# A change to a kernel

A Trainium2 kernel in raw Bass. Each change is traced through the code before it is run; then its result is given, and at the end why.

## The inputs

From the reference program:

~~~python
D_MODEL = 1024
BATCH = 1
SEQ = 256
DEPTH = 2
DEC_BATCH = 1
DEC_SEQ = 512
PAST_LEN = 128
N_MIXERS = 2
D_FF = 2816
FFN_RESIDUAL_WEIGHT = 0.5
CONV_WIDTH = 31
CONV_HALF = CONV_WIDTH // 2
N_HEADS = 8
QK_NOPE_DIM = 128
QK_ROPE_DIM = 64
V_HEAD_DIM = 128
Q_LORA_RANK = 384
KV_LORA_RANK = 256
ROPE_THETA = 10000.0
Q_BLOCK = 128
NORM_EPS = 1e-6
kernel_name = 'hybrid_conformer_mla_encoder'
_drawn_inputs = setup_inputs
def setup_inputs(seed: int = 0) -> dict:
    key = jax.random.key(seed)
    ks = iter(jax.random.split(key, 64))
    def w(shape, fan_in):
        return jax.random.normal(next(ks), shape, jnp.float32) * fan_in ** -0.5
    def g(n):
        return 1.0 + 0.01 * jax.random.normal(next(ks), (n,), jnp.float32)
    def b(n):
        return 0.01 * jax.random.normal(next(ks), (n,), jnp.float32)
    p = {}
    p['x_prompt'] = jax.random.normal(next(ks), (BATCH, SEQ, D_MODEL), jnp.float32)
    p['x_sample'] = jax.random.normal(next(ks), (DEC_BATCH, DEC_SEQ, D_MODEL), jnp.float32)
    def add_ffn(prefix):
        p[prefix + '_pre_g'] = g(D_MODEL)
        p[prefix + '_w_gate'] = w((D_MODEL, D_FF), D_MODEL)
        p[prefix + '_w_up'] = w((D_MODEL, D_FF), D_MODEL)
        p[prefix + '_w_down'] = w((D_FF, D_MODEL), D_FF)
        p[prefix + '_post_g'] = g(D_MODEL)
    add_ffn('l0_ffn1')
    p['l0_mix_pre_g'] = g(D_MODEL)
    p['l0_conv_w_pw1'] = w((D_MODEL, 2 * D_MODEL), D_MODEL)
    p['l0_conv_b_pw1'] = b(2 * D_MODEL)
    p['l0_conv_w_dw'] = w((CONV_WIDTH, D_MODEL), CONV_WIDTH)
    p['l0_conv_b_dw'] = b(D_MODEL)
    p['l0_conv_ln_g'] = g(D_MODEL)
    p['l0_conv_ln_b'] = b(D_MODEL)
    p['l0_conv_w_pw2'] = w((D_MODEL, D_MODEL), D_MODEL)
    p['l0_conv_b_pw2'] = b(D_MODEL)
    p['l0_mix_post_g'] = g(D_MODEL)
    add_ffn('l0_ffn2')
    add_ffn('l1_ffn1')
    p['l1_mix_pre_g'] = g(D_MODEL)
    p['l1_mla_w_dq'] = w((D_MODEL, Q_LORA_RANK), D_MODEL)
    p['l1_mla_q_norm_g'] = g(Q_LORA_RANK)
    p['l1_mla_w_uq'] = w((Q_LORA_RANK, N_HEADS * (QK_NOPE_DIM + QK_ROPE_DIM)), Q_LORA_RANK)
    p['l1_mla_w_dkv'] = w((D_MODEL, KV_LORA_RANK + QK_ROPE_DIM), D_MODEL)
    p['l1_mla_kv_norm_g'] = g(KV_LORA_RANK)
    p['l1_mla_w_uk'] = w((KV_LORA_RANK, N_HEADS * QK_NOPE_DIM), KV_LORA_RANK)
    p['l1_mla_w_uv'] = w((KV_LORA_RANK, N_HEADS * V_HEAD_DIM), KV_LORA_RANK)
    p['l1_mla_w_o'] = w((N_HEADS * V_HEAD_DIM, D_MODEL), N_HEADS * V_HEAD_DIM)
    p['l1_mix_post_g'] = g(D_MODEL)
    add_ffn('l1_ffn2')
    return p
def setup_inputs(seed=0):
    import zlib
    import numpy as np
    out = dict(_drawn_inputs(seed))
    spreads = {}
    factors = {'l0_ffn1_pre_g': 7.749,
     'l0_ffn1_post_g': 8.0,
     'l0_mix_pre_g': 7.321,
     'l0_conv_b_pw1': 4.33,
     'l0_conv_ln_g': 5.233,
     'l0_conv_ln_b': 4.063,
     'l0_mix_post_g': 7.168,
     'l0_ffn2_pre_g': 8.0,
     'l0_ffn2_post_g': 8.0,
     'l1_ffn1_pre_g': 8.0,
     'l1_ffn1_post_g': 8.0,
     'l1_mix_pre_g': 8.0,
     'l1_mla_q_norm_g': 8.0,
     'l1_mla_kv_norm_g': 8.0,
     'l1_mix_post_g': 64.0,
     'l1_ffn2_pre_g': 64.0,
     'l1_ffn2_post_g': 64.0,
     'l0_conv_b_dw': 4.219,
     'l0_conv_b_pw2': 3.575}
    for name, (base, spread) in spreads.items():
        noise = np.random.default_rng([zlib.crc32(name.encode()), seed]).standard_normal(out[name].shape)
        drawn = base * np.exp(spread * noise) if base else spread * noise
        out[name] = __import__('jax').numpy.asarray(drawn.astype(out[name].dtype))
    for name, factor in factors.items():
        out[name] = (out[name] * factor).astype(out[name].dtype)
    return out
~~~

## The kernel

This version passes the check below. Parts that the changes do not touch are left out, as marked.

~~~python
from contextlib import ExitStack
import concourse.bass as bass
from concourse import mybir
F32 = mybir.dt.float32
F32R = mybir.dt.float32r
I32 = mybir.dt.int32
ALU = mybir.AluOpType
ACT = mybir.ActivationFunctionType
AX_X = mybir.AxisListType.X
P = 128
D_MODEL = 1024
KT = D_MODEL // P
D_FF = 2816
PROMPT, SAMPLE = 256, 512
TOK = PROMPT + SAMPLE
TILES = TOK // P
HALF = TOK // 2
WIDE = 512
# ... lines 19 to 26 stand in the diff
PE_TAPS = (0, 4, 4, 4, 5, 6, 8, 11)
POOL_TAPS = (9, 9, 9, 9, 8, 8, 8, 7)
DVE_TAPS = [TAPS - p - g for p, g in zip(PE_TAPS, POOL_TAPS)]
CHAINED = [sum(DVE_TAPS[:c]) for c in range(9)]
PRODUCTS = [sum(POOL_TAPS[:c]) for c in range(9)]
POOLED = [sum(g - 1 for g in POOL_TAPS[:c]) for c in range(9)]
PAD = TAPS // 2
SEG = PROMPT + 2 * PAD
PADDED = SEG + SAMPLE + 2 * PAD
CONV_OUT = PADDED - 2 * PAD
PART = CONV_OUT // 2
CIN_SLOTS = 4
HEADS = 8
NOPE, ROPE, VDIM = 128, 64, 128
Q_RANK, KV_RANK = 384, 256
QT, KVT = Q_RANK // P, KV_RANK // P
LAT = QT + KVT + 1
KV_COLS = KV_RANK + ROPE
PAIRS = HEADS // 2
SCALE = float(NOPE + ROPE) ** -0.5
KEYS = SAMPLE // P
QK = 6 * HEADS
SEED = float(0x5F3759DF - (1 << 31))
ROOT_GAIN = 1024.0 / 27.0
def square_scale(count, factor=1.0):
    return ROOT_GAIN / factor / float(count) ** 0.5
def root_eps(factor=1.0):
    return EPS * (ROOT_GAIN / factor) ** 2
def factor(b):
    return 0.5 if SUBS[b] == "ffn" else 1.0
RING = 8
MLA_SLOTS = (0, 1, 2, 3, 4, 5, 6, 7, 0, 1, 2, 3, 0, 1, 2, 3, 0, 1, 2, 4, 5, 6, 7)
DQ, LATENT_W = 0, 4
# ... lines 60 to 68 stand in the diff
                UNIT[name] = len(SLOT)
                SLOT.append(slots[i])
                LOADED.append(i < loaded)
            free[turn % 2] = [slots[i] for i in after]
            return turn + 1
# ... lines 74 to 79 stand in the diff
        else:
            for c0, n in FFN_BLOCKS:
                for c in range(c0, c0 + n, 2):
                    if c < PLAIN:
                        turn = group([("column", b, c + k, g) for k in range(2) for g in range(2)])
                    else:
                        for g in range(2):
                            SUM_NO[len(SLOT)] = len(SUM_NO)
                            turn = group([("pair", b, c, g, k) for k in range(4)], 2, (0, 2, 3, 1))
                turn = group([("row", b, c, h) for h in range(2) for c in range(c0, c0 + n, 2)], 4,
                             (0, 1, 2, 3) if n == 4 else (2, 3, 0, 1))
place_units()
UNITS = len(SLOT)
LOADS = [sum(SLOT[i] == SLOT[u] and LOADED[i] for i in range(u + 1)) for u in range(UNITS)]
WHERE = [sum(LOADED[:u]) for u in range(UNITS)]
TASKS = []
for _u in range(UNITS):
    TASKS += ([("sums", _u)] if _u in SUM_NO else []) + [("split", _u)]
def blocks(b):
    return FFN_BLOCKS if SUBS[b] == "ffn" else ROW_BLOCKS
def column_unit(b, c):
    return UNIT0[b] + 2 * c if SUBS[b] == "conv" else UNIT["column", b, c, 0]
def row_unit(b, c, h=0):
    if SUBS[b] == "ffn":
        return UNIT["row", b, c // 2 * 2, h]
    return UNIT0[b] + (2 * KT if SUBS[b] == "conv" else 15) + c
VEC = {}
_col = 0
for _name, _n in (("b_pw1", 2 * KT), ("b_dw", KT), ("ln_g", KT), ("ln_b", KT), ("w_dw", KT * TAPS)):
    VEC[_name] = _col
    _col += _n
VECS = _col
PRE_ROW, POST_ROW, PW2_ROW, Q_ROW, KV_ROW, ROWS = 0, 6, 12, 13, 14, 15
PRODUCTS7 = (("A11", "B11"), ("S2", "T2"), ("A12", "B21"), ("S3", "T3"), ("S1", "T1"), ("A22", "T4"), ("S4", "B22"))
PAIR_UNIT = {"B11": (0, 0), "B21": (0, 1), "T3": (1, 0), "B22": (1, 1), "T1": (2, 0), "T2": (2, 1), "T4": (3, 0)}
PAIR_BANKS = ((0, 1, 2), (3, 6, 7))
# ... lines 116 to 122 stand in the diff
    return LAST_BANKS[j] if last else 4 + j % 2
def turn_bank(t):
    return {2: 2, 4: 4}.get(t, 6)
Q_KEYS = [(0, PROMPT) if t < 2 else (PROMPT, SAMPLE) for t in range(TILES)]
class Plan:
    def __init__(self):
        self.steps = []
        self.q = {}
        self.d = {}
        self.pairs = {}
        self.lat, self.lat_turn = {}, {}
        self.up_start, self.up_end, self.out_start, self.out_end = [], [], [], []
        self.freed = {}
        self.clock = 0.0
        self.free_at = {}
        self.task = 0
    @property
    def split(self):
        return TASKS[self.task][1] if self.task < len(TASKS) else UNITS
    def add(self, us, *step):
        self.steps.append(step)
        self.clock += us
    def free(self, unit, *event):
        self.freed[unit] = event
        self.free_at[unit] = self.clock
    def weights(self, ahead=7.0, until=None):
        while self.task < len(TASKS):
            kind, u = TASKS[self.task]
            if until is not None and u > until:
                break
            if until is None:
                first = max([i for i in SUM_NO if i <= u], default=-9)
                need = range(u, u + 4) if kind == "sums" else (() if u < first + 4 else (u,))
                if any(before(i) is not None and (before(i) not in self.free_at or self.clock < self.free_at[before(i)]
                                                  + (ahead if LOADED[i] else 0.0)) for i in need):
                    break
            self.add(0.0, kind, u)
            self.task += 1
            if until is None:
                break
def before(u):
    return max((i for i in range(u) if SLOT[i] == SLOT[u]), default=None)
def plan():
    s = Plan()
    def up(b, c, half, middle=()):
        q = s.q[b, c, half]
        s.weights(until=column_unit(b, c) + 1)
        for part in range(2):
            s.add(4.15, "up", b, c, half, part, q)
            for step in middle if part == 0 else ():
                s.add(0, *step)
            if part == 1 and half == 1:
                for g in range(2):
                    s.free(column_unit(b, c) + g, "up", q + 1)
            s.weights()
    def number_ups(b, order):
        for c, half in order:
            s.q[b, c, half] = len(s.q)
    def down(b, n, t, h, j):
        c0, nc = blocks(b)[n]
        d = len(s.d)
        s.d[b, n, t, h] = d
        ffn, last = SUBS[b] == "ffn", n == len(blocks(b)) - 1
        s.weights(until=row_unit(b, c0 + nc - 1, 1 if last else h))
        s.add(0.68 * nc, "down", b, n, t, h, j, d)
        if t == TILES - 1 and ffn:
            for c in range(c0, c0 + nc, 2):
                s.free(row_unit(b, c, h), "out", d + 1)
        elif t == TILES - 1 and h == 1:
            for c in range(c0, c0 + nc):
                s.free(row_unit(b, c), "out", d + 1)
        s.weights()
    def products(b, c, g):
        m, u = len(s.pairs), UNIT["pair", b, c, g, 0]
        s.pairs[b, c, g] = m
# ... lines 198 to 203 stand in the diff
            if (c, g, i) == (CHUNKS - 2, 1, 3):
                s.add(0, "reload", b)
            s.weights()
    def last_down(b):
        n = len(blocks(b)) - 1
        more = b + 1 < len(SUBS)
        for t in range(TILES + 1):
            if more and t >= 2:
                s.add(0, "x_square", b + 1, t - 2)
            if t >= 1:
                s.add(0, "gain", b, t - 1)
            for h in range(2):
                if t < TILES:
                    down(b, n, t, h, 2 * t + h)
                if more and t == TILES - 1 and h == 0:
                    turn(b + 1, 2)
            if t < TILES:
                s.add(0, "square", b, t)
            if more and t >= 2:
                s.add(0, "norms", b, t - 1)
            elif t >= 1:
                s.add(0, "post", b, t - 1)
            if more and t in (3, 4):
                turn(b + 1, t - 3)
    def turn(b, t):
        s.add(0.9, "turn", b, t)
# ... lines 230 to 236 stand in the diff
            nonlocal pool
            before_ = s.split
            s.weights(**until)
            pool = max(pool, s.clock if s.split > before_ else 0) + 2.4 * (s.split - before_)
        def pool_until(clock):
            nonlocal pool
            while pool < clock and at_p[0] < inputs[0]:
                c, k = at_p
                s.add(0, "product", c, k)
                pool += 1.9 if k > 0 else 0.9
                at_p[1] += 1
                if at_p[1] == POOL_TAPS[c]:
                    added[c] = pool
                    at_p[:] = c + 1, 0
        def dve_until(clock):
            nonlocal dve
            while dve < clock and at_d[0] < inputs[0] and at_d[0] in tapped:
                c, j = at_d
                if j == 0:
                    dve = max(dve, tapped[c])
                if j < DVE_TAPS[c]:
                    s.add(0, "chain", c, j)
                    dve += 1.1
                    at_d[1] += 1
                else:
                    pool_until(dve)
                    if c not in added:
                        pool_until(1e9 if dve + 1.9 > clock else pool + 1e-9)
                        if c not in added:
                            dve = min(pool, clock)
                            continue
                    dve = max(dve, added[c]) + 1.3
                    s.add(0, "convolved", c)
                    at_d[:] = c + 1, 0
            dve = max(dve, clock)
        def item(c, half):
            nonlocal dve
            up(b, c, half)
            pool_until(s.clock)
            dve_until(s.clock + 0.7)
            s.add(0, "glu", b, c, half, s.q[b, c, half])
            dve += 0.7
            if half == 1:
                inputs[0] = c + 1
            splits()
        def taps(c):
# ... lines 283 to 297 stand in the diff
        while at_d[0] < KT:
            pool_until(dve + 4)
            dve_until(dve + 2)
    def opening(b, order):
        for i, (c, half) in enumerate(order):
# ... lines 303 to 321 stand in the diff
        s.out_start.append(len(s.d))
        s.up_start.append(len(s.q))
        if b == 0:
            for t in range(4):
                s.add(0, "enter", t)
                if t < 3:
                    s.add(0, "pre", 0, t)
                if t == 2:
                    s.weights(until=1)
                if t >= 1:
                    turn(0, t - 1)
            s.weights(until=2)
        if kind == "ffn":
            first = [(c, half) for half in range(2) for c in range(PLAIN)]
            number_ups(b, first)
            opening(b, first)
            for n, (c0, nc) in enumerate(FFN_BLOCKS):
                for c in range(max(c0, PLAIN), c0 + nc, 2):
                    for g in range(2):
                        products(b, c, g)
                if n < len(FFN_BLOCKS) - 1:
# ... lines 343 to 356 stand in the diff
                s.add(0.9, "stats", t)
            s.add(0.9, "back", 0)
            s.add(0.9, "back", 1)
            s.add(0.9, "stats", 3)
            for t in range(TILES):
                for h in range(2):
                    down(b, 0, t, h, 2 * t + h)
                if t + 2 < TILES:
                    s.add(0.9, "back", t + 2)
                if t + 4 < TILES:
                    s.add(0.9, "stats", t + 4)
            last_down(b)
        else:
            q_parts = iter(range(TILES))
            kv_parts = iter(range(TILES))
            def lat_turn(which, t):
                s.lat_turn[which, t] = len(s.lat_turn)
                s.add(0.35, "lat_turn", which, t)
            def latent(which):
                t = next(q_parts if which == "q" else kv_parts)
                s.lat[which, t] = len(s.lat)
                s.add(4.15 if which == "q" else 3.5, "latent", which, t, s.lat[which, t])
                if (which, t) == ("q", 5):
                    for i in range(3):
                        s.free(UNIT0[b] + i, "latent", s.lat["q", 5] + 1)
                s.weights()
            latent("q")
            turn(b, 3)
            s.add(0, "pre", b, 5)
            latent("q")
            turn(b, 4)
            latent("q")
            turn(b, 5)
            latent("q")
            latent("kv")
            latent("q")
            latent("kv")
            lat_turn("q", 0)
            lat_turn("kv", 0)
            latent("q")
            for t in range(1, 5):
                latent("kv")
                lat_turn("q", t)
                if t < 4:
                    lat_turn("kv", t)
            lat_turn("q", 5)
            for t in range(4, 6):
                lat_turn("kv", t)
            for t in range(TILES):
                s.add(2.0, "rope_q", t)
                if t >= 1:
                    s.add(0.45, "rope_turn", t - 1)
                if t == 1:
                    s.weights(until=UNIT0[b] + KV_UNIT[0])
                if t in (2, 4):
                    s.add(1.6, "proj", 0, (t - 2) // 2)
            s.add(0.45, "rope_turn", 5)
            for i in range(2, 6):
                s.add(1.0, "proj", 0, i)
            for n in range(QK + 2):
                h, i = n // 6, n % 6
                if n < QK:
                    s.add(1.1, "score", n)
                    if h + 1 < HEADS:
                        s.add(1.2, "proj", h + 1, i)
                        p = (h + 1) // 2
                        if (h + 1) % 2 == 1:
                            if i == 1:
                                s.free(UNIT0[b] + QN_UNIT[p], "proj", 6 * (h + 1) + 2)
                            if i == 5:
                                s.free(UNIT0[b] + KV_UNIT[p], "proj", 6 * (h + 1) + 6)
                if 1 <= n <= QK:
                    s.add(0, "divide", n - 1)
                if n >= 2:
                    s.add(0.4, "probs_turn", n - 2)
                if n >= 5 and n % 2 == 1:
                    s.add(0.6, "value", (n - 5) // 2)
                s.weights()
            s.add(0.6, "value", QK // 2 - 1)
            for i in range(4, 8):
                s.free(UNIT0[b] + i, "attention", QK // 2)
# ... lines 438 to 446 left out
def trunk(nc, x_in, weights, vectors, rows, rope_in, ident_in, y_out, x_kept):
    work = plan()
    with ExitStack() as ctx:
# ... lines 450 to 465 left out
        w_hi = sbuf("w_hi", [P, RING, D_MODEL], F32R)
        w_stage = sbuf("w_stage", [P, RING, D_MODEL])
        w_lo = over("w_lo", [P, RING, D_MODEL], spot["w_stage"], F32R)
# ... lines 469 to 490 left out
        assert room >= block_bytes + 3 * HALF * 4, room
# ... lines 492 to 494 left out
        tap_w = over("tap_w", [P, 2, max(PE_TAPS), P], spare + (2 * CONV_OUT * 4 + 31) // 32 * 32)
# ... lines 496 to 510 left out
        assert room >= max(2 * CONV_OUT * 4 + 2 * max(PE_TAPS) * P * 4 + 32, 4 * D_MODEL * 4,
# ... lines 512 to 516 left out
        w_loaded = [sem(f"w_loaded{s}") for s in range(RING)]
# ... lines 518 to 562 left out
        def sum_parts(b, i, part):
            def block(n, j):
                return (sums[n][:, j] if isinstance(n, int) else
                        xn[:, j, 4 * (int(n[1]) - 1):4 * int(n[1]), cols(2 - int(n[0]))]).bitcast(F32)
            one, op, two = {1: ("21", ALU.add, "22"), 2: (1, ALU.subtract, "11"), 3: ("11", ALU.subtract, "21"),
                            4: ("12", ALU.subtract, 2)}[i]
            hi, lo = raw_sums[i][:, 0], raw_sums[i][:, 1]
            if part == "h":
                return lo, block(one, 0), block(two, 0), op
            if part == "l":
                return hi, block(one, 1), block(two, 1), op
            if part == "s":
                return lo, lo, hi, ALU.add
            return sums[i][:, 1], lo, sums[i][:, 0].bitcast(F32), ALU.subtract
        def sum_group(u):
            return next((i for i in range(u - 3, u + 1) if i in SUM_NO), None)
        def unit_columns(u):
            return WIDE if sum_group(u) == u - 3 else D_MODEL
        def hid_chunk(c):
            return c - max(s for s, _ in FFN_BLOCKS if s <= c)
        def wait_free(engine, u):
            if before(u) is None:
                return
            what, n = work.freed[before(u)]
            if what == "up":
                engine.wait_ge(up_full, n)
            elif what == "out":
                engine.wait_ge(out_full, n)
            elif what == "pair":
                engine.wait_ge(pair_full, n)
            elif what == "latent":
                engine.wait_ge(lat_full, n)
            elif what == "proj":
                engine.wait_ge(proj_full, n)
            else:
                engine.wait_ge(pv_full, n)
        def qr(h, i, rows_, cols_):
            return xn[rows_, i, h + 1, cols_] if h + 1 < HEADS else qr7[i][rows_, cols_]
        def own_rows(h):
            return slice(h % 2 * ROPE, (h % 2 + 1) * ROPE)
        def rope_places(t):
            def places(i):
                even = [(xn[0:ROPE, i, 1:8:2, toks(t)], (0, 4))]
                odd = [(xn[ROPE:P, i, 2:7:2, toks(t)], (0, 3)), (qr7[i][ROPE:P, toks(t)].rearrange(
                    "p (a n) -> p a n", a=1), (3, 1))]
                return even, odd
            return tuple(zip(places(0), places(1)))
        def turned_pairs(t, e, p0, n):
            return ps[e * ROPE:(e + 1) * ROPE, 6 + t % 2, p0 * P:(p0 + n) * P].rearrange("p (a n) -> p a n", a=n)
        def tap_in(c, j):
            return cin[:, c % CIN_SLOTS, j:j + CONV_OUT]
        def halves(t):
            return t.rearrange("p (a n) -> p a n", a=2)
        def taps_sum(c, own=False):
            base = 0 if own else 4 + 2 * (c % 2)
            return ps[:, base:base + 2, 0:PART]
        LN_BANKS = (0, 2, 6)
        block = ctx.enter_context(nc.Block())
        @block.sync
        def _(sp):
            def row(to, n, loaded):
                sp.dma_start(to, rows[n:n + 1, :].broadcast_to([P, D_MODEL])).then_inc(loaded, 16)
            def load(u):
                sp.dma_start(w_stage[:, SLOT[u], :], weights[WHERE[u]]).then_inc(w_loaded[SLOT[u]], 16)
            def load_x(t):
                sp.dma_start(x[:, t, :], x_in[toks(t), :]).then_inc(x_loaded[t], 16)
            load_x(0)
            row(g_pre[:, :], PRE_ROW, pre_loaded)
            sp.dma_start(ident[:, :], ident_in).then_inc(ident_loaded, 16)
            load_x(1)
            load_x(2)
            load(0)
            load(1)
            load_x(3)
            load(2)
            load_x(4)
            load_x(5)
            load(3)
            load(4)
            load(5)
# ... lines 643 to 653 stand in the diff
                    if u == middle and kind != "mla" and b + 1 < len(SUBS):
                        sp.wait_ge(xn_ready, TILES * (b + 1))
                        row(g_pre[:, :], PW2_ROW if kind == "conv" else PRE_ROW + b + 1, pre_loaded)
                if u == UNIT0[2]:
                    sp.wait_ge(y_done, work.out_start[1] + 2 * TILES)
                    row(g_pre[:, :], PRE_ROW + 2, pre_loaded)
                if u == UNIT0[4] + LATENT_W:
                    sp.wait_ge(out_full, work.out_end[3])
                    sp.dma_start(lat_g[:, 0:Q_RANK], rows[Q_ROW:Q_ROW + 1, 0:Q_RANK].broadcast_to([P, Q_RANK])
                                 ).then_inc(lat_g_loaded, 16)
                    sp.dma_start(lat_g[:, Q_RANK:], rows[KV_ROW:KV_ROW + 1, 0:KV_RANK].broadcast_to([P, KV_RANK])
                                 ).then_inc(lat_g_loaded, 16)
                wait_free(sp, u)
                if u == row_unit(4, 4):
                    row(g_pre[:, :], PRE_ROW + 5, pre_loaded)
                load(u)
            for t in range(TILES):
                sp.wait_ge(x_done, norm_no(5, t) + 1)
                sp.dma_start(y_out[toks(t), :], x[:, t, :]).then_inc(stored, 16)
            sp.wait_ge(stored, 16 * TILES)
        @block.gpsimd
        def _(pool):
            done = [0, 0]
            for kind, *at in work.steps:
                if kind == "split":
                    done[0] += 1
                elif kind == "rope_q" and at[0] < 4:
                    done[1] += 4
                if kind == "rope_q" and at[0] < 4:
                    pool.wait_ge(lat_full, 2 * TILES)
                    if at[0] == 3:
                        pool.wait_ge(lat_done, 2 * TILES)
                    for h in (2 * at[0], 2 * at[0] + 1):
                        other = own_rows(h + 1)
                        for i in range(2):
                            if h + i > 0:
                                pool.wait_ge(blanks, 2 * h + i)
                            pool.wait_ge(w_split, done[0])
                            pool.memset(qr(h, i, other, slice(0, TOK)).bitcast(F32), 0.0).then_inc(blanks, 1)
                elif kind == "split":
                    u, = at
                    s = SLOT[u]
                    if u > UNIT0[4]:
                        pool.wait_ge(blanks, done[1])
                    pool.wait_ge(w_rounded, u + 1)
                    n, first = unit_columns(u), sum_group(u)
                    if first is not None:
                        pool.wait_ge(w_sum, 4 * SUM_NO[first] + 4)
                    pool.tensor_tensor(w_lo[:, s, 0:n], w_stage[:, s, 0:n], w_hi[:, s, 0:n].bitcast(F32),
                                       ALU.subtract).then_inc(w_split, 1)
                elif kind == "sums":
                    u, = at
                    n, (b1, b2, t12, t4) = 4 * SUM_NO[u], [w_stage[:, SLOT[u + i], :] for i in range(4)]
                    for i in range(2):
                        pool.wait_ge(w_loaded[SLOT[u + i]], 16 * LOADS[u + i])
                        wait_free(pool, u + 2 + i)
                    pool.tensor_tensor(t12[:, 0:WIDE], b2[:, 0:WIDE], b1[:, 0:WIDE], ALU.subtract).then_inc(w_sum, 1)
                    pool.wait_ge(w_sum, n + 1)
                    pool.tensor_tensor(t12[:, WIDE:], b2[:, WIDE:], t12[:, 0:WIDE], ALU.subtract).then_inc(w_sum, 1)
                    pool.tensor_tensor(b2[:, 0:WIDE], b2[:, WIDE:], b2[:, 0:WIDE], ALU.subtract).then_inc(w_sum, 1)
                    pool.wait_ge(w_sum, n + 2)
                    pool.tensor_tensor(t4[:, 0:WIDE], b1[:, WIDE:], t12[:, WIDE:], ALU.subtract).then_inc(w_sum, 1)
                elif kind == "gain":
                    b, t = at
                    if t > 0:
                        pool.wait_ge(x_done, norm_no(b, t))
                    pool.wait_ge(y_sq, 2 * norm_no(b, t) + 2)
                    if t == 0:
                        pool.wait_ge(post_loaded, 16 * (b + 1))
                    pool.tensor_tensor(y[:, t, :], y[:, t, :], g_post[:, :], ALU.mult).then_inc(y_gain, 1)
                elif kind == "product":
                    c, k = at
                    if k > 0:
                        n = PRODUCTS[c] + k
                        pool.wait_ge(product_done, n + 1)
                        if k == 1 and c >= 2:
                            pool.wait_ge(conv_done, c - 1)
                        if k > 1:
                            pool.wait_ge(pool_added, POOLED[c] + k - 1)
                        so_far = tap_out[(n - 1) % 3] if k == 1 else pacc[:, c % 2, :]
# ... lines 734 to 742 left out
        def _(pe):
# ... lines 744 to 787 left out
            def down(b, n, t, h, j, d):
                c0, nc_ = blocks(b)[n]
                last = n == len(blocks(b)) - 1
                if SUBS[b] == "ffn":
                    if t == 0 and (h == 0 or not last):
                        pe.wait_ge(w_split, row_unit(b, c0 + nc_ - 1, 1 if last else h) + 1)
                    if t in (0, 3) and h == 0:
                        if n == 0:
                            pe.wait_ge(up_done, work.q[b, PLAIN - 1, t // 3] + 1)
# ... lines 797 to 800 left out
                if SUBS[b] == "ffn":
                    pass
                elif SUBS[b] == "conv":
# ... lines 804 to 815 left out
                for k in range(nc_):
                    if SUBS[b] == "ffn":
# ... lines 818 to 822 left out
            def turn(b, t):
                no = norm_no(b, t)
                pe.wait_ge(xn_ready, no + 1)
                for i in range(2):
                    if t in (2, 4) and b > 0:
                        pe.wait_ge(y_done, work.out_end[b - 1] - (2 if t == 2 else 0))
                    elif t in (0, 1) and no > 0:
                        pe.wait_ge(turn_done, 2 * (no - 1) + i + 1)
                    elif t in (3, 5):
                        pe.wait_ge(turn_done, 2 * (no - 2) + i + 1)
                    for k in range(4):
                        mm = pe.transpose(ps[:, turn_bank(t) + i, k * P:(k + 1) * P],
                                          y[:, t, (4 * i + k) * P:(4 * i + k + 1) * P], ident[:, :])
                    mm.then_inc(turn_full, 1)
            def taps(c):
# ... lines 838 to 844 left out
                for i in range(PE_TAPS[c]):
                    at = tap_in(c, TAPS - PE_TAPS[c] + i)
                    for a in range(2):
                        mm = pe.matmul(taps_sum(c)[:, a, :], tap_w[:, c % 2, i, :], at[:, a * PART:(a + 1) * PART],
# ... lines 849 to 866 left out
            def latent(which, t, i):
                pe.wait_ge(turn_done, 2 * norm_no(4, t + 1))
                pe.wait_ge(w_split, UNIT0[4] + (3 if which == "q" else 7))
# ... lines 870 to 889 left out
            def rope_q(t):
                pe.wait_ge(lat_turned, work.lat_turn["q", t] + 1)
                pe.wait_ge(w_split, UNIT0[4] + 8)
# ... lines 893 to 908 left out
            def proj(h, i):
# ... lines 910 to 916 left out
                if i < 2:
                    u = UNIT0[4] + QN_UNIT[p]
# ... lines 919 to 922 left out
                elif i < 4:
                    u = UNIT0[4] + KV_UNIT[p]
# ... lines 925 to 928 left out
                else:
                    u = UNIT0[4] + KV_UNIT[p]
# ... lines 931 to 973 left out
            for kind, *at in work.steps:
# ... lines 975 to 980 left out
                elif kind == "turn":
                    turn(*at)
# ... lines 983 to 1005 left out
        def _(act):
            def split(u):
                s, n, first = SLOT[u], unit_columns(u), sum_group(u)
                if first is None or u == first:
                    act.wait_ge(w_loaded[s], 16 * LOADS[u])
                else:
                    act.wait_ge(w_sum, 4 * SUM_NO[first] + (0, 3, 2, 4)[u - first])
                act.activation(w_hi[:, s, 0:n], w_stage[:, s, 0:n], ACT.Copy).then_inc(w_rounded, 1)
            def up(b, c, half, part, q):
# ... lines 1015 to 1018 left out
                if SUBS[b] == "conv":
# ... lines 1020 to 1025 left out
            def take(b, c, half, q):
                c0 = max(s for s, _ in FFN_BLOCKS if s <= c)
# ... lines 1028 to 1047 left out
            def block_sum(b, n):
# ... lines 1049 to 1052 left out
            def spill(b, t):
# ... lines 1054 to 1084 left out
            def turn(b, t):
                for i in range(2):
                    act.wait_ge(turn_full, 2 * norm_no(b, t) + i + 1)
                    act.activation(xn[:, 0, 4 * i:4 * i + 4, toks(t)], ps[:, turn_bank(t) + i, :].rearrange(
                        "p (a n) -> p a n", a=4), ACT.Copy).then_inc(turn_hi, 1)
            def tap_weights(c):
                if c >= 3:
                    act.wait_ge(taps_full, c - 2)
                for i in range(PE_TAPS[c]):
                    ins = act.activation(tap_w[:, c % 2, i, :], ident[:, :], ACT.Copy,
# ... lines 1095 to 1166 left out
            for kind, *at in work.steps:
                if kind == "up" and SUBS[at[0]] == "conv" and not vec_waited:
# ... lines 1169 to 1176 left out
                elif kind == "block_sum":
                    block_sum(*at)
                elif kind == "spill":
                    spill(*at)
# ... lines 1181 to 1192 left out
                elif kind == "turn":
                    turn(*at)
                elif kind == "tap_w":
# ... lines 1196 to 1215 left out
        def _(dve):
# ... lines 1217 to 1236 left out
            def take(b, c, half, q):
                c0 = max(s for s, _ in FFN_BLOCKS if s <= c)
# ... lines 1239 to 1294 left out
            def block_sum(b, n):
                i, part = SUM_STEPS[n]
                f = FFNS.index(b)
                if (i, part) == (4, "h"):
                    dve.wait_ge(up_full, work.q[b, PLAIN - 1, 0] + 1)
# ... lines 1300 to 1307 left out
            def down(b, n, t, h, j, d):
# ... lines 1309 to 1313 left out
                elif SUBS[b] == "conv":
# ... lines 1315 to 1318 left out
            def add_scaled(b, t, r):
                dve.wait_ge(y_gain, norm_no(b, t) + 1)
                if SUBS[b] == "ffn":
# ... lines 1322 to 1367 left out
            def turn(b, t):
                for i in range(2):
                    dve.wait_ge(turn_hi, 2 * norm_no(b, t) + i + 1)
                    dst = [xn[:, j, 4 * i:4 * i + 4, toks(t)] for j in range(2)]
                    dve.tensor_tensor(dst[1], ps[:, turn_bank(t) + i, :].rearrange("p (a n) -> p a n", a=4),
                                      dst[0].bitcast(F32), ALU.subtract).then_inc(turn_done, 1)
# ... lines 1374 to 1524 left out
            for kind, *at in work.steps:
# ... lines 1526 to 1535 left out
                elif kind == "block_sum":
                    block_sum(*at)
# ... lines 1538 to 1545 left out
                elif kind == "turn":
                    turn(*at)
# ... lines 1548 to 1573 left out
WEIGHT_SETS = (("ffn", "l0_ffn1_"), ("conv", "l0_conv_"), ("ffn", "l0_ffn2_"),
               ("ffn", "l1_ffn1_"), ("mla", "l1_mla_"), ("ffn", "l1_ffn2_"))
PRE = ("l0_ffn1_pre_g", "l0_mix_pre_g", "l0_ffn2_pre_g", "l1_ffn1_pre_g", "l1_mix_pre_g", "l1_ffn2_pre_g")
POST = tuple(n.replace("_pre_", "_post_") for n in PRE)
def kernel(**inputs):
# ... lines 1579 to 1581 left out
    a = {k: np.asarray(t) for k, t in inputs.items()}
    units = np.zeros((sum(LOADED), P, D_MODEL), np.float32)
# ... lines 1584 to 1593 left out
    for kind, pre in WEIGHT_SETS:
        if kind == "ffn":
            gate, up, down = (a[pre + n] for n in ("w_gate", "w_up", "w_down"))
            for c0, n in FFN_BLOCKS:
                for c in range(c0, c0 + n, 2):
                    for part, k in ((gate, 0), (up, 0), (gate, 1), (up, 1)) if c < PLAIN else (
# ... lines 1600 to 1604 left out
        elif kind == "conv":
# ... lines 1606 to 1631 left out
    assert u == sum(LOADED)
# ... lines 1633 to 1661 left out
~~~

## The check

Each version is built for the chip and then run in the instruction-level simulator with its race detector on. The run must end, and the outputs must be finite and agree with the reference within bounds. A version can fail by a data race, a semaphore race, a deadlock, NaN or inf, wrong values, a read of memory that it has not written, or a refusal by the build. The simulator fills memory that was never written with NaN and refuses most reads of bytes that still belong to an earlier tile.

## Change 1, to the kernel above

~~~diff
--- before.py
+++ after.py
@@ -19,8 +19,8 @@
 EPS = 1e-6
 SUBS = ("ffn", "conv", "ffn", "ffn", "mla", "ffn")
 CHUNKS = D_FF // P
-FFN_BLOCKS = ((0, 4), (4, 2), (6, 4), (10, 4), (14, 4), (18, 4))
-PLAIN = 4
+FFN_BLOCKS = ((0, 2), (2, 4), (6, 4), (10, 4), (14, 4), (18, 4))
+PLAIN = 2
 FFNS = [b for b, kind in enumerate(SUBS) if kind == "ffn"]
 ROW_BLOCKS = ((0, 4), (4, 4))
 TAPS = 31
@@ -60,9 +60,9 @@
 QN_UNIT, KV_UNIT = (3, 9, 11, 13), (8, 10, 12, 14)
 UNIT0, SLOT, LOADED, UNIT, SUM_NO = [], [], [], {}, {}
 def place_units():
+    free, turn = [list(range(4)), list(range(4, 8))], 1
     for b, kind in enumerate(SUBS):
         UNIT0.append(len(SLOT))
-        free, turn = [list(range(4)), list(range(4, 8))], 0
         def group(names, loaded=4, after=(0, 1, 2, 3)):
             slots = free[turn % 2]
             for i, name in enumerate(names):
@@ -74,6 +74,8 @@
         if kind == "mla":
             SLOT.extend(MLA_SLOTS)
             LOADED.extend([True] * len(MLA_SLOTS))
+            assert turn % 2 == 0
+            free, turn = [list(range(4)), list(range(4, 8))], 0
         elif kind == "conv":
             for i in range(0, 3 * KT, 4):
                 turn = group([("conv", i + k) for k in range(4)])
@@ -116,7 +118,7 @@
 PAIR_OUT = ((2, 2, 0, 1), (4, 5, 1, 0), (5, 6, 0, 0), (6, 7, 1, 1))
 SUM_STEPS = [(1, "h"), (1, "l"), (1, "s"), (3, "h"), (3, "l"), (3, "s"), (1, "p"), (2, "h"),
              (2, "l"), (2, "s"), (3, "p"), (2, "p"), (4, "h"), (4, "l"), (4, "s"), (4, "p")]
-SUMS_BEHIND = {2: (0,), 3: (1, 2), 4: (3, 4, 5), 5: (6, 7, 8), 6: (9, 10, 11), 9: (12,), 12: (13,), 15: (14,), 18: (15,)}
+SUMS_BEHIND = {1: (0, 1), 2: (2, 3, 4), 3: (5, 6, 7, 8), 6: (9,), 8: (10,), 10: (11,), 12: (12,), 14: (13,)}
 SUMS_READY = {i: SUM_STEPS.index((i, "p")) + 1 for i in range(1, 5)}
 LAST_BANKS = (4, 5, 0, 1, 4, 5, 0, 1, 2, 3, 4, 5)
 def out_bank(last, j):
@@ -198,6 +200,8 @@
         for i in range(7):
             s.weights(until=u + (0, 2, 2, 2, 2, 3, 3)[i])
             s.add(2.08, "pair", b, c, g, i, m)
+            if (c, g) == (PLAIN, 0) and i in (1, 2):
+                s.add(0, "block_sum", b, 13 + i)
             for k, last in ((0, 2), (2, 4), (3, 5), (1, 6)):
                 if i == last:
                     s.free(u + k, "pair", 7 * m + i + 1)
@@ -230,7 +234,7 @@
         if SUBS[b] == "ffn" and b > 0:
             s.add(0, "spill", b, t)
     def convolution(b):
-        dve = pool = s.clock
+        dve = pool = s.clock - 7.4
         at_d, at_p, inputs = [0, 0], [0, 0], [0]
         tapped, added = {0: 0.0, KT - 1: 0.0}, {}
         def splits(**until):
@@ -283,15 +287,12 @@
             s.add(1.34 * PE_TAPS[c], "taps", c)
             tapped[c] = s.clock if c < KT - 1 else 0.0
             splits()
+        inputs[0] = 2
         s.add(0, "tap_w", 1)
-        item(0, 1)
-        s.add(0, "tap_w", 2)
-        item(1, 1)
         for c in range(2, KT):
             item(c, 0)
             taps(c - 1)
-            if c > 2:
-                s.add(0, "tap_w", c)
+            s.add(0, "tap_w", c)
             item(c, 1)
         taps(KT - 1)
         splits(until=row_unit(b, 5))
@@ -303,19 +304,15 @@
             middle = []
             if i == 0 and b == 0:
                 middle = [("pre", 0, 3), ("enter", 4), ("pre", 0, 4), ("enter", 5), ("pre", 0, 5)]
-            if SUBS[b] == "conv" and i == 1:
-                middle = [("turn", b, 4)]
-            if SUBS[b] == "ffn" and i == 3:
-                middle = [("turn", b, 5)] + [("spill", b, 5)] * (b > 0)
+            if i == 1:
+                middle = [("turn", b, 4)] + [("spill", b, 4)] * (SUBS[b] == "ffn" and b > 0)
             up(b, c, half, middle)
             s.add(0, "take" if SUBS[b] == "ffn" else "glu", b, c, half, s.q[b, c, half])
             if i == 0 and b > 0:
                 s.add(0, "pre", b, 5)
-            if SUBS[b] == "conv":
-                turn(b, (3, 5)[i]) if i < 2 else None
-            else:
-                if i in (1, 2):
-                    turn(b, i + 2)
+            if i < 2:
+                turn(b, (3, 5)[i])
+            if SUBS[b] == "ffn":
                 for k in SUMS_BEHIND.get(i, ()):
                     s.add(0, "block_sum", b, k)
     for b, kind in enumerate(SUBS):
@@ -343,14 +340,14 @@
                     for h in range(2):
                         for t in range(TILES):
                             down(b, n, t, h, TILES * h + t)
-                            for k in SUMS_BEHIND.get(8 + TILES * h + t, ()) if n == 0 else ():
+                            for k in SUMS_BEHIND.get(4 + TILES * h + t, ()) if n == 0 else ():
                                 s.add(0, "block_sum", b, k)
             last_down(b)
         elif kind == "conv":
             first = [(c, half) for half in range(2) for c in range(2)]
             rest = [(c, half) for c in range(2, KT) for half in range(2)]
             number_ups(b, first + rest)
-            opening(b, first[:2])
+            opening(b, first)
             convolution(b)
             s.weights(until=row_unit(b, 7))
             for t in range(3):
@@ -643,11 +640,9 @@
             row(g_post[:, :], POST_ROW, post_loaded)
             sp.dma_start(vec[:, :], vectors).then_inc(vec_loaded, 16)
             sp.dma_start(rope[:, :, :, :], rope_in).then_inc(rope_loaded, 16)
-            load(6)
-            load(7)
-            for u in [i for i in range(RING, UNITS) if LOADED[i]]:
+            for u in [i for i in range(6, UNITS) if LOADED[i]]:
                 for b, kind in enumerate(SUBS):
-                    middle = UNIT0[b] + (KV_UNIT[1] if kind == "mla" else 9)
+                    middle = UNIT0[b] + (KV_UNIT[1] if kind == "mla" else 7)
                     if u == middle and b > 0:
                         sp.wait_ge(y_gain, TILES * b)
                         row(g_post[:, :], POST_ROW + b, post_loaded)
~~~

### Trace

1. The diff, hunk by hunk.
- `FFN_BLOCKS` and `PLAIN`: two plain chunks instead of four. Affects unit tables, `hid` chunk numbers and the order of ups.
- `place_units`: `free, turn` now persist across subs, with `turn` starting at 1. They reset after the mla sub, under an assert. Affects `SLOT`, `w_hi`, `w_stage`.
- `SUMS_BEHIND`: the 16 block sums move earlier.
- `products`: block sums 14 and 15 go behind pairs 1 and 2 of the first product group.
- `convolution`: the modelled clocks start 7.4 earlier. Items (0,1) and (1,1) leave it, and `tap_w` 2 moves.
- `opening`: FFN turns 3, 4, 5 take conv's places, with `spill` 4 in the middle. The conv opening takes all of `first`.
- Down key 8 becomes 4.
- `sync`: unguarded `load(6)` and `load(7)` go, the loop starts at 6, and `middle` becomes +7.

2. Does the assert hold? An FFN now has one column group and one row group in block 0. Each of the other five blocks has four pair groups and one row group. That is 2 + 25 = 27. From 1: 28 after sub 0, 34 after conv (six groups), 61 and 88 after the next two. 88 is even, so the assert passes. `group` reads `free` and `turn` from the enclosing function and returns `turn + 1`, so the closure is legal.

3. First slots. Units 0–3 take slots 4–7 and units 4, 5 take slots 0, 1; `after` for n = 2 gives `[2,3,0,1]`. Units 6–9 return to 4–7, with 6 and 7 loaded. Units 10–13 take 2, 3, 0, 1, with 10 and 11 loaded.
- `load(0)` to `load(5)` without a wait therefore hit six distinct, unused slots.
- Unit 6 has `before` = 0 and now passes through `wait_free(sp, u)`, which requires `up_full` >= 3. Keeping the old bare `load(6)` would have overwritten slot 4, so its removal is needed.

4. Units 12 and 13 are made by Pool in slots 0, 1, where the rows of block 0 were. `wait_free(pool, u + 2 + i)` waits on "out" for units 4, 5. Is that event earlier in the plan? Block 0 has no products, so its twelve downs come first, and `s.free(row_unit(b, c, h), "out", d + 1)` fires at t = 5 of each h. `weights` without `until` checks `free_at`, and the forced `until=u + ...` runs only inside `products`. No cycle.

5. Sub boundaries.
- Sub 0's last rows are group 27, in the upper half, while conv starts with group 28 in the lower half, whose users were pairs.
- Conv rows are groups 32 and 33. FFN 2 columns are group 34, over conv rows 0–3, which are freed by the first conv down block. FFN 2's block-0 rows are group 35, over conv rows 4 and 5, freed in `last_down`.
- FFN 3 columns are group 61, and the preceding rows are group 60 in the other half.
- FFN 3's last rows are group 87, slots 4–7, so MLA units 0–3 in slots 0–3 follow pairs. The `out_full` wait at `UNIT0[4] + LATENT_W` still precedes slots 4–7.
- Sub 5 columns in slots 0–3 replace MLA row units 15–18, freed after the first row block.

`before(u)` is computed over the whole list, so every reuse keeps its wait.

6. `middle` = +7. The loop visits only loaded units. In an FFN +6 and +7 are the loaded pair units; +9 would now be unloaded and the rows would never arrive. In conv +7 is loaded. For b = 0 unit 7 lies inside the loop. It waits for `xn_ready` >= 6, and `pre(0, 5)` sits in the middle of the first up, which needs units 0 and 1 only. For b > 0 `pre(b, 5)` follows the first item. The counts of `pre_loaded` and `post_loaded` do not change.

7. FFN turns. Half 1 is tiles 3–5. Order of steps: up 0, take, `pre` 5, turn 3, half of up 1, turn 4, rest of up 1, turn 5, up 2.
- Turns 3 and 5 use banks 6, 7 with the wait `turn_done` >= `2 * (no - 2) + i + 1`, the previous user of those banks.
- Turn 4 uses banks 4, 5 and for b > 0 waits for `out_end[b - 1]`. For b = 0 no earlier down has used them.
- The first downs, in banks 4 + j % 2, stand behind `up_done` of the half-1 ups for t = 3 and of half 0 for t = 0. On PE they also follow the half-1 ups. The up banks and the turn wait inside up lie in left-out lines; the conv opening already interleaved turns this way.

8. Spill. `turn` itself adds a spill for FFN with b > 0; the middle adds (b, 4) explicitly. Tiles 0–5 each get one, in order, and all are issued before block sum 0, because `turn(b, 5)` precedes the sums at i = 1. Formerly sum 0 preceded spill 5, so the issue order is tighter now. The completion wait is not printed.

9. Do sums read `xn` too early? Sum 1 is "21" + "22", which is half 0. It follows turn 5 on both ACT and DVE. Sum 3 is "11" − "21" and needs half 1. Step 3 now stands behind item 2, after DVE has run turn 5. Item 2 is itself a half-1 up, so its results follow the turned tiles.

10. Sum coverage: i = 1: 0, 1; i = 2: 2–4; i = 3: 5–8; keys 6, 8, 10, 12, 14: 9–13; pairs: 14, 15. Keys 4 + 6h + t run 4 to 15, with no clash with i = 0..3. All sixteen appear once, in order.
- S2 (ready at 12) is finished at step 11, before pair 1. S3 and S1 finish at or before step 10, before pairs 3 and 4.
- S4 (ready at 16) has step 15 behind pair 2 and is read at pair 6. PE executes nothing for S4 earlier, so no wait need point to a later step.
- `(4, "h")` waits for `q[b, PLAIN - 1, 0] + 1`, which is both half-0 ups. If S4 replaces A21, no product of the seven reads A21, and its sums precede.

11. Could scratch for sum 4 share bytes with what pairs 0–2 write? The definitions of `raw_sums` and the pair handlers are left out, so it stays undecided. This is the riskiest new overlap.

12. Convolution. `inputs[0] = 2` matches glus 0 and 1, now in the opening before any chain. `tap_w` 2 goes to buffer 0, which taps(0) (`PE_TAPS` 0) never used. `tap_w` 3 waits `taps_full` >= 1 before reusing buffer 1. Taps(2) comes after `tap_w` 2 in the plan.

13. Can Pool's `conv_done` wait make a cycle? `product(c, 1)` waits for `convolved(c - 2)`, and product c is emitted only after item(c, 1). With T as the start, DVE runs chain 0 (22 × 1.1) from −7.4. By item(2, 0) Pool has emitted all nine products of c = 0 (8.7). By item(2, 1) at 22, `convolved` 0 is out. `convolved` 1 falls near 41, before item(3, 1) ends at 44; `convolved` 2 near 64 against 66; `convolved` 3 near 86 against 89. Each comes before the product that waits for it. Only the order of steps changes. No cycle appears.

14. Weighing. Every slot reuse, turn bank and sum order that the printed lines show is closed. The riskiest new access is PE's pair 6 reading S4, produced amid the products; step order and `SUMS_READY` 16 support it, though the wait itself is unseen. Next comes the overlap of step 11, which would be a race or wrong values. The forecast is a pass, with moderate confidence.

Verdict before the run: it passes the check (chance of passing: 68 in 100).

### Result

The version passed the check.

## Why change 1 passed

A near version deadlocked:

~~~text
DeadlockException: Deadlock detected!
simulate(): machine quiescent with 6 timeline(s) still parked — deadlock:
  Core 0: DVE waits for SP, SP waits for PE, PE waits for DVE.
  Core 0: DVE is stuck at I-24105 (TensorScalarPtr, kernel.py:1321): pre_loaded (Sem109) is 16 and must be >= 32. SP I-255 (DMACopy, kernel.py:619) would add 16, but comes 10 instructions after I-235, where SP is stuck; 2 more instructions would add to it.
  Core 0: SP is stuck at I-235 (DMACopy, kernel.py:621): out_full (Sem127) is 68 and must be >= 71. PE I-6418 (Matmult, kernel.py:740) would add 1, but comes 20 instructions after I-6397, where PE is stuck; 267 more instructions would add to it.
[cut]
~~~

From that version to this one:

~~~diff
--- before.py
+++ after.py
@@ -61,7 +61,7 @@
 UNIT0, SLOT, LOADED, UNIT, SUM_NO = [], [], [], {}, {}
 def place_units():
+    free, turn = [list(range(4)), list(range(4, 8))], 1
     for b, kind in enumerate(SUBS):
         UNIT0.append(len(SLOT))
-        free, turn = [list(range(4)), list(range(4, 8))], 0
         def group(names, loaded=4, after=(0, 1, 2, 3)):
             slots = free[turn % 2]
@@ -75,4 +75,6 @@
             SLOT.extend(MLA_SLOTS)
             LOADED.extend([True] * len(MLA_SLOTS))
+            assert turn % 2 == 0
+            free, turn = [list(range(4)), list(range(4, 8))], 0
         elif kind == "conv":
             for i in range(0, 3 * KT, 4):
@@ -641,5 +643,5 @@
             for u in [i for i in range(6, UNITS) if LOADED[i]]:
                 for b, kind in enumerate(SUBS):
-                    middle = UNIT0[b] + (KV_UNIT[1] if kind == "mla" else 9)
+                    middle = UNIT0[b] + (KV_UNIT[1] if kind == "mla" else 7)
                     if u == middle and b > 0:
                         sp.wait_ge(y_gain, TILES * b)
~~~

The weakest place is SP's load loop, which visits only units with `LOADED[i]` true. With `FFN_BLOCKS` starting `(0, 2)`, an FFN's units 0–3 are columns, 4–5 rows and 6–9 the first pair group, where `i < loaded` marks only 6 and 7. `middle` therefore has to name a loaded unit, and `else 7` does. Before the change, unit 9 was a loaded row unit.

The near version kept `else 9`. In sub 0, `u == middle` never held, so conv's `g_pre` row was never issued. DVE stopped with `pre_loaded` at 16, needing 32. I-255, 10 instructions after I-235, fits conv's own `PW2_ROW` load: units 0–8, `g_post`, then `g_pre`.

SP stood at `out_full` 71 because `turn` reset to 0 per sub. Sub 0's last rows were group 26, in the lower half, where conv starts; 71 is `d` = 70 plus 1, tile 5, h = 0. The persistent `free, turn` now puts those rows in the other half. That wait shows where SP stopped; the unissued row would starve DVE in any case. `else 7` without the slot hunk: not run.

The rule, that a trigger in a filtered loop must equal an element visited, comes from the code. The message shows the effect.

The trace in hindsight. Step 6 decided it: "+9 would now be unloaded and the rows would never arrive" is the near version's deadlock. Steps 2 and 5 place the last rows and the next sub in opposite halves; 27 groups per FFN and 28, 34, 61, 88 recount correctly. Step 14 named the S4 read and the scratch overlap as the main risks, while the run near by broke at step 6's place. Steps 7, 8 and 11 leaned on left-out lines: the up waits, the spill's completion wait, `raw_sums`. Step 13 rested on the plan's modelled times. For this simulator run the pass settles the S4 wait, the scratch overlap of step 11 and the `conv_done` order; it settles nothing about the chip.

To carry over. When block sizes change and a loop over loaded units issues side transfers at a fixed offset, recompute whether that offset still names a loaded unit in every sub, and which counter would stay short if it does not.
